# A change to a kernel

A Trainium2 kernel in raw Bass. Each change is traced through the code before it is run; then its result is given, and at the end why.

## The inputs

From the reference program:

~~~python
D_MODEL = 2048
BATCH = 1
SEQ = 256
DEPTH = 2
N_META = 16
BLOCK = 128
META_PAD = BLOCK - N_META
SB_HEADS = 8
SB_HEAD_DIM = 128
SB_W = SB_HEADS * SB_HEAD_DIM
MLA_HEADS = 8
Q_LORA = 512
KV_LORA = 256
NOPE_DIM = 128
ROPE_DIM = 64
V_DIM = 128
MLA_W = MLA_HEADS * V_DIM
ROPE_THETA = 10000.0
D_FF = 5632
CONV_W = 3
EPS = 1e-6
IN_WIDTHS = (SB_W, SB_W, SB_W, Q_LORA, KV_LORA, ROPE_DIM, D_MODEL, D_MODEL)
D_IN = SB_W * 3 + Q_LORA + KV_LORA + ROPE_DIM + 2 * D_MODEL
kernel_name = "hybrid_stickbreak_mla_convglu"
_drawn_inputs = setup_inputs
def setup_inputs(seed: int = 0) -> dict:
    key = jax.random.key(seed)
    ks = jax.random.split(key, 20)
    f32 = jnp.float32
    def nrm(k, shape, scale):
        return jax.random.normal(k, shape, f32) * scale
    def gain(k, shape):
        return 1.0 + 0.02 * jax.random.normal(k, shape, f32)
    return {
        "x": nrm(ks[0], (BATCH, SEQ, D_MODEL), 1.0),
        "meta_tokens": nrm(ks[1], (N_META, D_MODEL), 1.0),
        "norm_mix": gain(ks[2], (DEPTH, D_MODEL)),
        "w_in": nrm(ks[3], (DEPTH, D_MODEL, D_IN), D_MODEL ** -0.5),
        "q_norm": gain(ks[4], (DEPTH, Q_LORA)),
        "w_uq": nrm(ks[5], (DEPTH, Q_LORA, MLA_HEADS * (NOPE_DIM + ROPE_DIM)), Q_LORA ** -0.5),
        "kv_norm": gain(ks[6], (DEPTH, KV_LORA)),
        "w_ukv": nrm(ks[7], (DEPTH, KV_LORA, MLA_HEADS * (NOPE_DIM + V_DIM)), KV_LORA ** -0.5),
        "w_sb_out": nrm(ks[8], (DEPTH, SB_W, D_MODEL), SB_W ** -0.5),
        "w_mla_out": nrm(ks[9], (DEPTH, MLA_W, D_MODEL), MLA_W ** -0.5),
        "w_o": nrm(ks[10], (DEPTH, D_MODEL, D_MODEL), D_MODEL ** -0.5),
        "norm_ffn": gain(ks[11], (DEPTH, D_MODEL)),
        "w_up": nrm(ks[12], (DEPTH, D_MODEL, 2 * D_FF), D_MODEL ** -0.5),
        "conv_w": nrm(ks[13], (DEPTH, CONV_W, 2 * D_FF), CONV_W ** -0.5),
        "conv_b": nrm(ks[14], (DEPTH, 2 * D_FF), 0.02),
        "w_down": nrm(ks[15], (DEPTH, D_FF, D_MODEL), D_FF ** -0.5),
        "final_norm": gain(ks[16], (D_MODEL,)),
    }
def setup_inputs(seed=0):
    import zlib
    import numpy as np
    out = dict(_drawn_inputs(seed))
    spreads = {}
    factors = {'norm_mix': 4.095,
     'q_norm': 8.0,
     'kv_norm': 8.0,
     'norm_ffn': 2.799,
     'conv_b': 2.814,
     'final_norm': 2.895}
    for name, (base, spread) in spreads.items():
        noise = np.random.default_rng([zlib.crc32(name.encode()), seed]).standard_normal(out[name].shape)
        drawn = base * np.exp(spread * noise) if base else spread * noise
        out[name] = __import__('jax').numpy.asarray(drawn.astype(out[name].dtype))
    for name, factor in factors.items():
        out[name] = (out[name] * factor).astype(out[name].dtype)
    return out
~~~

## The kernel

This version passes the check below. Parts that the changes do not touch are left out, as marked.

~~~python
from contextlib import ExitStack
import numpy as np
import concourse.bass as bass
from concourse import mybir
F32 = mybir.dt.float32
F32R = mybir.dt.float32r
ALU = mybir.AluOpType
ACT = mybir.ActivationFunctionType
AX_X = mybir.AxisListType.X
P = 128
D_MODEL, SEQ, N_META, DEPTH = 2048, 256, 16, 2
HEADS, HEAD_DIM = 8, 128
# ... lines 13 to 15 left out
C = D_MODEL // P
CQ, CKV = Q_LORA // P, KV_LORA // P
FF = D_FF // P
PHASES = 2
FP = FF // PHASES
DK = FP // 2
# ... lines 22 to 24 left out
FULL, MINI, DOWN = (8, 8), (8, 4), (6, 5)
A_SLOTS = CQ + CKV + 1
B_SLOTS, B_UNITS = 4, 7
C_SLOTS, C_UNITS = 6, 8
# ... lines 29 to 40 left out
class Layer:
    def __init__(self, n):
# ... lines 43 to 47 left out
        slots = [A_SLOTS, B_SLOTS * HEADS, C_SLOTS * C // 2, C]
        units = [A_SLOTS, B_UNITS * HEADS, C_UNITS * C // 2, C]
        for _ in range(PHASES):
            slots += [2 * FP, 2 * C]
            units += [2 * FP, C]
        g = [n * sum(slots) + sum(slots[:i]) for i in range(len(slots) + 1)]
        u = [n * sum(units) + sum(units[:i]) for i in range(len(units) + 1)]
        self.slot_a, self.slot_b, self.slot_c, self.slot_d = g[:4]
        self.unit_a, self.unit_b, self.unit_c, self.unit_d = u[:4]
        self.slot_up, self.slot_down = g[4:8:2], g[5:8:2]
# ... lines 58 to 75 left out
def slot_sizes(g):
    for ly in LAYERS:
        if g < ly.slots:
            if ly.slot_b <= g < ly.slot_c and (g - ly.slot_b) % B_SLOTS == 3:
                return MINI
            if any(first <= g < first + 2 * C for first in ly.slot_down):
                return DOWN
            return FULL
def wait_above_zero(eng, sem, value):
    if not isinstance(value, int) or value > 0:
        eng.wait_ge(sem, value)
# ... lines 87 to 90 left out
def ahead(split, base, step, s, i):
    at = base + s + 2
    where = at + step * i
    sizes = slot_sizes(where) if isinstance(i, int) else slot_sizes(at + step)
    if sizes is None:
        return lambda e: None
    if isinstance(i, int):
        return lambda e: split(where, 0, 0, e, sizes)
    return lambda e: split(at, step, i, e, sizes)
def trunk(nc, xt, w_lat, w_qkv, w_mini, w_mix, w_out, w_up, w_down, vecs, consts, out):
    with ExitStack() as ctx:
        def sb(name, shape, dt):
            return ctx.enter_context(nc.sbuf_tensor(name, shape, dt))
        def sem(name):
            return ctx.enter_context(nc.semaphore(name))
        x = sb("x", [P, C, T], F32)
        xg_hi = sb("xg_hi", [P, C, T], F32R)
        xg_lo = sb("xg_lo", [P, C, T], F32R)
        act_r = sb("act_r", [P, 64, T], F32R)
        o_hi, o_lo = act_r[:, 0:16], act_r[:, 16:32]
        mg_hi, mg_lo = act_r[:, 32:48], act_r[:, 48:64]
        mid_hi, mid_lo = act_r[:, 0:FP], act_r[:, FP:2 * FP]
        lat_hi, lat_lo = act_r[:, 32:38], act_r[:, 38:44]
        q_hi, q_lo, k_hi, k_lo = (act_r[:, 44 + i] for i in range(4))
        qn_hi, qn_lo, kn_hi, kn_lo = (act_r[:, 48 + i] for i in range(4))
        qr_hi, qr_lo, kr_hi, kr_lo = (act_r[0:ROPE, 52 + i] for i in range(4))
        vflat = act_r[:, 56:64].rearrange("p a b -> p (a b)")
        sv_hi, sv_lo, mv_hi, mv_lo = (vflat[:, 384 * i:384 * (i + 1)] for i in range(4))
        prob_r = sb("prob_r", [P, 4 * SB_W], F32R)
# ... lines 120 to 126 stand in the diff
        ev = [tmp[:, 0, 0:T], tmp[:, 1, 0:T]]
        v_f, vm_f = tmp[:, 2, 0:T], tmp[:, 3, 0:T]
        rope_a, rope_b = tmp[0:ROPE, 4, 0:T], tmp[0:ROPE, 5, 0:T]
        att = sb("att", [P, 3 * SB_W], F32)
        sa, spf, prob = (att[:, SB_W * i:SB_W * (i + 1)] for i in range(3))
        con_f = att[:, 0:K_R]
        acc = sb("acc", [P, T], F32)
        acc_q, acc_kv = sa[:, 0:T], spf[:, 0:T]
        sq = sb("sq", [P, T], F32)
        ms = sb("ms", [P, T], F32)
        r_main = sb("r_main", [P, T], F32)
        r_q = sb("r_q", [P, T], F32)
        r_kv = sb("r_kv", [P, T], F32)
        rope_q = sb("rope_q", [P, T], F32)
        small = sb("small", [P, 12], F32)
        mx, nmx, sums, rs = (small[:, 3 * i:3 * i + 3] for i in range(4))
        vec = sb("vec", [P, V_FINAL + C], F32)
        con = sb("con", [P, P + P + T], F32)
        x_sq = tmp[:].rearrange("p a b -> p (a b)")[:, 0:4 * T].rearrange("p (k t) -> p k t", t=T)
        ident, ones, rope_t = con[:, 0:P], con[:, P:2 * P], con[:, 2 * P:2 * P + T]
        con_r = sb("con_r", [P, K_R], F32R)
        id_r, tri_r, none_r = con_r[:, 0:P], con_r[:, K_TRI:K_TRI + P], con_r[:, K_ONE:K_ONE + P]
        sbm_r, mlm_r = con_r[:, K_SBM:K_SBM + SB_W], con_r[:, K_MLM:K_MLM + MLA_W + 16]
        U0, U1, U2, SS, SM, PB, PV, VT = (
            ctx.enter_context(nc.psum_tensor(n, [P, 512], F32))
# ... lines 152 to 161 stand in the diff
        tile_hi = sem("tile_hi")
        tile_split = sem("tile_split")
        sq_done, sq_added = sem("sq_done"), sem("sq_added")
        ssq_summed, ms_ready, ln_done, r0_ready, newton, r_ready = (
            sem(n) for n in ("ssq_summed", "ms_ready", "ln_done", "r0_ready", "newton", "r_ready"))
        conr_ready, init_done = sem("conr_ready"), sem("init_done")
        lat_hi_done, lat_split = sem("lat_hi_done"), sem("lat_split")
        kr_parts, kr_f, kr_hi_done, kr_split = sem("kr_parts"), sem("kr_f"), sem("kr_hi_done"), sem("kr_split")
        ropeq_ready = sem("ropeq_ready")
        q_hi_done, q_split, k_hi_done, k_split = (sem(n) for n in ("q_hi_done", "q_split", "k_hi_done", "k_split"))
        qn_hi_done, qn_split, kn_hi_done, kn_split = (
            sem(n) for n in ("qn_hi_done", "qn_split", "kn_hi_done", "kn_split"))
        qr_f, qr_hi_done, qr_split = sem("qr_f"), sem("qr_hi_done"), sem("qr_split")
        sv_t, sv_hi_done, sv_split = sem("sv_t"), sem("sv_hi_done"), sem("sv_split")
        mv_t, mv_hi_done, mv_split = sem("mv_t"), sem("mv_hi_done"), sem("mv_split")
        sb_scores, sp_act, sp_f, sp_hi_done, sp_split = (
            sem(n) for n in ("sb_scores", "sp_act", "sp_f", "sp_hi_done", "sp_split"))
        sb_cum, w_f, w_hi_d, w_spl, sb_pv = (sem(n) for n in ("sb_cum", "w_f", "w_hi_d", "w_spl", "sb_pv"))
        mla_scores, mx_ready, nmx_ready, p_exp, rs_ready, p_norm, p_t = (
            sem(n) for n in ("mla_scores", "mx_ready", "nmx_ready", "p_exp", "rs_ready", "p_norm", "p_t"))
        p_hi_done, p_split, mla_pv = sem("p_hi_done"), sem("p_split"), sem("mla_pv")
        osb_hi, osb_split = sem("osb_hi"), sem("osb_split")
        om_hi, om_split = sem("om_hi"), sem("om_split")
        gate_ready = sem("gate_ready")
        mg_f, mg_hi_done, mg_split = sem("mg_f"), sem("mg_hi_done"), sem("mg_split")
        acc_zero = sem("acc_zero")
        cv0, cv1, cv2 = sem("conv_tap0"), sem("conv_tap1"), sem("conv_tap2")
        silu_done = sem("silu_done")
        mid_f, mid_hi_done, mid_split = sem("mid_f"), sem("mid_hi_done"), sem("mid_split")
        gain_done, y_ready, y_pool = sem("gain_done"), sem("y_ready"), sem("y_pool")
        def scale_part(eng, part):
            tiles = slice(4 * part, 4 * part + 4)
            r = r_main[:, N_META:T].rearrange("p (o t) -> p o t", o=1).to_broadcast([P, 4, SEQ])
            return eng.tensor_tensor(x[:, tiles, N_META:T], x[:, tiles, N_META:T], r, ALU.mult).then_inc(
                y_pool if part == 3 else y_ready, 1)
# ... lines 197 to 219 stand in the diff
            for ly in LAYERS:
# ... lines 221 to 244 stand in the diff
                sp.dma_start(out[:, tiles], x[:, tiles, N_META:T]).then_inc(stored, 16)
            sp.wait_ge(stored, 64)
        @block.tensor
        def _(pe):
            def mm3(dst, a, b, start, stop):
                pe.matmul(dst, a[0], b[0], start=start, stop=False, skip_group_check=True)
                pe.matmul(dst, a[0], b[1], start=False, stop=False, skip_group_check=True)
                return pe.matmul(dst, a[1], b[0], start=False, stop=stop, skip_group_check=True)
            def half(base, step, i, e):
                pe.wait_ge(w_split, 2 * base + e + 1 + 2 * step * i)
                return (2 * base + e) % 4
            def bank_free(base, step, i, back=2):
                wait_above_zero(pe, unit_evac, base + 1 - back + step * i)
            def weights(b, t):
                return ws_hi[:, b, t, :], ws_lo[:, b, t, :]
            def unit(ly, bank, slot, unit0, step, ustep, i, src, lo_col, first_wait=None, sizes=FULL, back=2):
                bank_free(unit0, ustep, i, back)
                k = 0
                for e in range(2):
                    b = half(slot, step, i, e)
                    for t in range(sizes[e]):
                        if first_wait:
                            first_wait(k)
                        last = mm3(bank[:, 0:T - lo_col], weights(b, t), (src[0][:, k, lo_col:T], src[1][:, k, lo_col:T]),
                                   start=k == 0, stop=k == sum(sizes) - 1)
                        k += 1
                    last.then_inc(w_used, 1)
            def ssq(norm, squares, lo_col, *parts):
# ... lines 273 to 279 left out
            def latents(ly):
                for s in range(A_SLOTS):
# ... lines 282 to 285 left out
                    unit(ly, A_BANKS[s], ly.slot_a + s, ly.unit_a + s, 0, 0, 0, (xg_hi, xg_lo),
                         ly.qs if s < CQ else 0, wait, back=2 if s < 2 else 3)
                    if s == (1 if ly.n == 0 else 0):
                        if ly.n == 0:
                            pe.wait_ge(ones_loaded, 16)
# ... lines 291 to 294 left out
            def project(ly, h, s):
                if s < 3:
                    unit(ly, U[s % 2], ly.slot_b + s, ly.unit_b + s, B_SLOTS, B_UNITS, h, (xg_hi, xg_lo),
# ... lines 298 to 300 left out
                for u, (bank, l0, nk, lo_col) in enumerate(((U1, 0, CQ, ly.qs), (U0, 0, CQ, ly.qs), (PB, CQ, CKV, 0), (U2, CQ, CKV, 0))):
# ... lines 302 to 307 left out
                    if u % 2 == 0:
                        b, t = half(ly.slot_b + 3, B_SLOTS, h, u // 2), 0
# ... lines 310 to 315 left out
            def sb_score(ly, h):
                tiles, width = ly.sb_tiles()
# ... lines 318 to 321 left out
                for k0, kn, q0, qn, col in tiles:
# ... lines 323 to 325 left out
            def turn(bank, src, tiles, done):
                for i, (k0, kn) in enumerate(tiles):
                    last = pe.transpose(bank[0:kn, P * i:P * i + P], src[:, k0:k0 + kn], ident)
# ... lines 329 to 337 left out
            def mla_score(ly, h):
# ... lines 339 to 342 left out
                t0 = M_T0 + (16 if ly.last else 0)
                pe.matmul(SM[:, 0:M_T0], id_r, mlm_r[:, 0:M_T0], start=True, stop=False, skip_group_check=True)
                pe.matmul(SM[:, M_T0:MLA_W], id_r, mlm_r[:, t0:t0 + 16], start=False, stop=False, skip_group_check=True)
# ... lines 346 to 351 left out
            def sb_cumsum(ly, h):
                tiles, _ = ly.sb_tiles()
                pe.wait_ge(sp_split, ly.head + h + 1)
                for a, (_, kn, q0, _, col) in enumerate(tiles):
                    for k0b, knb, q0b, qnb, colb in tiles[a:]:
# ... lines 357 to 370 left out
            def mla_turn(ly, h):
                pe.wait_ge(p_norm, 3 * (ly.head + h + 1))
                tiles = ly.mla_tiles()
                for b, (k, q) in enumerate(((1, 1), (1, 2), (2, 2))):
                    k0, col = MLA_TILES[k][0], tiles[q][3]
                    pe.transpose(PB[:, P * b:P * b + P], prob[:, col + k0:col + k0 + P], ident)
                for q0, qn, _, col in tiles:
# ... lines 378 to 389 left out
            def mix_pair(ly, i, between=(None, None, None)):
                slot, un = ly.slot_c, ly.unit_c
                for s in range(4):
                    unit(ly, U[s % 2], slot + s, un + s, C_SLOTS, C_UNITS, i, (xg_hi, xg_lo), ly.qs,
# ... lines 394 to 396 left out
                for s in range(4):
                    pe.wait_ge((osb_split, om_split)[s % 2], ly.head + HEADS)
                    bank_free(un + 4 + s, C_UNITS, i)
                    b = half(slot + 4 + s // 2, C_SLOTS, i, s % 2)
# ... lines 401 to 412 left out
            for ly in LAYERS:
# ... lines 414 to 439 left out
                with pe.Fori(0, C // 2) as i:
                    for s in range(2):
                        wait = (lambda k: pe.wait_ge(mg_split, C * ly.n + k + 1)) if s == 0 else None
                        unit(ly, U[s], ly.slot_d + s, ly.unit_d + s, 2, 2, i, (mg_hi, mg_lo), ly.qs, wait)
                for ph in range(PHASES):
                    def up_pair(j, with_ssq=False):
                        for s in range(2):
                            wait = (lambda k: pe.wait_ge(tile_split, ly.xs + k + 1)) if s == 0 else None
                            unit(ly, U[s], ly.slot_up[ph] + s, ly.unit_up[ph] + s, 2, 2, j, (xg_hi, xg_lo), ly.qs, wait)
                            if with_ssq and s == 0:
                                ssq(ly.norm + 3, ly.sq + CQ + CKV + C, ly.qs)
                    if ph == 0:
                        up_pair(0, True)
                        with pe.Fori(1, FP) as j:
                            up_pair(j)
                    else:
                        with pe.Fori(0, FP) as j:
                            up_pair(j)
                    with pe.Fori(0, C // 2) as i:
                        for s in range(2):
                            m = s
                            bank_free(ly.unit_down[ph] + m, 2, i)
                            k = 0
                            for half_n in range(4):
                                slot = ly.slot_down[ph] + 2 * m + half_n // 2
                                b = half(slot, 4, i, half_n % 2)
                                for t in range(DOWN[half_n % 2]):
                                    if s == 0:
                                        pe.wait_ge(mid_split, FF * ly.n + FP * ph + k + 1)
                                    last = mm3(U[m][:, 0:T - ly.fo], weights(b, t),
                                               (mid_hi[:, k, ly.fo:T], mid_lo[:, k, ly.fo:T]), k == 0, k == FP - 1)
                                    k += 1
                                last.then_inc(w_used, 1)
            ssq(4 * DEPTH, LAYERS[-1].sq + CQ + CKV + 2 * C, N_META)
        @block.scalar
# ... lines 475 to 486 stand in the diff
            def tile_gain(m, col, ready, count, lo_col):
                act.wait_ge(ready, count)
                act.activation(xg_hi[:, m, lo_col:T], x[:, m, lo_col:T], ACT.Copy,
                               scale=vec[:, bass.ds(m + col, 1)]).then_inc(tile_hi, 1)
            def inv_rms(norm, dst, lo_col):
                act.wait_ge(ms_ready, norm + 1)
                act.activation(dst[:, lo_col:T], ms[:, lo_col:T], ACT.Ln).then_inc(ln_done, 1)
                act.wait_ge(ln_done, norm + 1)
                act.activation(dst[:, lo_col:T], dst[:, lo_col:T], ACT.Exp, scale=-0.5).then_inc(r0_ready, 1)
            def before_q(ly, h):
                _, w = ly.sb_tiles()
                H = ly.head + h
                act.wait_ge(sb_scores, H + 1)
                act.activation(sa[:, 0:w], SS[:, 0:w], ACT.Abs).then_inc(sp_act, 1)
                act.wait_ge(sp_act, 3 * H + 1)
                act.activation(sa[:, 0:w], sa[:, 0:w], ACT.Exp, scale=-1.0).then_inc(sp_act, 1)
                act.wait_ge(sp_act, 3 * H + 2)
                act.activation(sa[:, 0:w], sa[:, 0:w], ACT.Ln, bias=1.0).then_inc(sp_act, 1)
                hi(sp_hi[:, 0:w], spf[:, 0:w], sp_f, H + 1, sp_hi_done)
                ahead(w_half, ly.slot_b, B_SLOTS, 3, h)(1)
            def after_q(ly, h, W):
                _, w = ly.sb_tiles()
                H = ly.head + h
                act.wait_ge(nmx_ready, H + 1)
                for i, (q0, qn, kn, col) in enumerate(ly.mla_tiles()):
                    last = act.activation(prob[0:qn, col:col + kn], SM[0:qn, col:col + kn], ACT.Exp,
                                          bias=nmx[0:qn, i:i + 1], accum_out=sums[0:qn, i:i + 1])
                last.then_inc(p_exp, 1)
# ... lines 515 to 519 left out
            def after_k(ly, h):
# ... lines 521 to 523 left out
                act.activation(pb_hi, PB[:, 0:384], ACT.Copy).then_inc(p_hi_done, 1)
            def after_v(ly, h):
                hi(o_hi[:, h + HEADS, ly.qs:T], PV[:, 0:T - ly.qs], mla_pv, ly.head + h + 1, om_hi)
            def project(ly, h, s, between=None):
                H = ly.head + h
                W = ahead(w_half, ly.slot_b, B_SLOTS, s, h)
# ... lines 530 to 541 left out
                    hi(qn_hi[:, ly.qs:T], ev[0][:, ly.qs:T], unit_evac, u + 4, qn_hi_done)
                    hi(qr_hi[:, ly.qs:T], rope_a[:, ly.qs:T], qr_f, H + 1, qr_hi_done)
                    W(0)
                    hi(sv_hi, VT[:, 0:384], sv_t, H + 1, sv_hi_done)
                    hi(kn_hi, ev[1], unit_evac, u + 6, kn_hi_done)
            def head(ly, h):
                before_q(ly, h - 1)
                project(ly, h, 0, after_q)
                project(ly, h, 1)
                after_k(ly, h - 1)
                project(ly, h, 2)
                after_v(ly, h - 1)
                project(ly, h, 3)
            def mix_pair(ly, i, tail=None):
                if tail is not None:
                    before_q(ly, tail)
                for s in range(C_SLOTS):
                    W = ahead(w_half, ly.slot_c, C_SLOTS, s, i)
                    W(0)
                    if tail is not None and s == 0:
                        after_q(ly, tail, W)
                    else:
                        W(1)
                    if s < 4:
                        act.wait_ge(unit_evac, ly.unit_c + s + 1 + C_UNITS * i)
                        act.activation(tmp[:, s, ly.qs:T], tmp[:, s, ly.qs:T], ACT.Sigmoid).then_inc(gate_ready, 1)
                    else:
                        hi(mg_hi[:, 2 * i + s - 4, ly.qs:T], tmp[:, 6, ly.qs:T], mg_f, C * ly.n + s - 3 + 2 * i, mg_hi_done)
# ... lines 570 to 577 stand in the diff
                    tile_gain(m, V_MIX, x_loaded[part], 16, 0)
                if part == 1:
                    w_half(0, 0, 0, 1, FULL)
            w_half(1, 0, 0, 0, FULL)
            act.activation(x_sq, x[:, 8:12], ACT.Square).then_inc(x_squared, 1)
            w_half(1, 0, 0, 1, FULL)
            act.wait_ge(x_summed, 1)
            act.activation(x_sq, x[:, 12:16], ACT.Square).then_inc(x_squared, 1)
            act.wait_ge(vec_rest, 16)
# ... lines 587 to 598 stand in the diff
                        act.wait_ge(unit_evac, ly.unit_a + s + 1)
                        act.activation(lat_hi[:, s, lo_col:T], ev[s % 2][:, lo_col:T], ACT.Copy,
# ... lines 601 to 607 stand in the diff
                project(ly, 0, 2)
                inv_rms(ly.norm + 2, r_kv, 0)
                project(ly, 0, 3)
                looped(act, 1, HEADS, lambda h: head(ly, h))
                mix_pair(ly, 0, HEADS - 1)
                looped(act, 1, C // 2, lambda i: mix_pair(ly, i))
                def residual(i, slot0, count, unit0, col):
                    for mm in range(2):
                        for s in range(count):
                            W = ahead(w_half, slot0 + count * mm, 2 * count, s, i)
                            W(0)
                            W(1)
                            if s == count - 1 and col == V_FINAL:
                                m = 2 * i + mm
                                act.wait_ge(sq_done, ly.sq + CQ + CKV + C + m + 1)
                                act.activation(x[:, m, N_META:T], x[:, m, N_META:T], ACT.Copy,
                                               scale=vec[:, bass.ds(m + col, 1)]).then_inc(gain_done, 1)
                            elif s == count - 1 and col is not None:
                                tile_gain(2 * i + mm, col, unit_evac, unit0 + mm + 1 + 2 * i, ly.qs)
                looped(act, 0, C // 2, lambda i: residual(i, ly.slot_d, 1, ly.unit_d, ly.vec + V_FFN))
                for ph in range(PHASES):
                    def mid(j):
                        hi(mid_hi[:, j, ly.fo:T], tmp[:, 6, ly.fo:T], mid_f, FF * ly.n + FP * ph + j + 1, mid_hi_done)
                    def up_pair(j, first=False):
                        pair = FF * ly.n + FP * ph + j
                        for s in range(2):
                            W = ahead(w_half, ly.slot_up[ph], 2, s, j)
                            W(0)
                            if s == 0 and not first:
                                mid(j - 1)
                            if first and ph == 0 and s == 0:
                                act.preload_act_table_set("natural_log_exp_and_others")
                                inv_rms(ly.norm + 3, r_main, ly.qs)
                            W(1)
                            cw = ly.vec + V_CONV + (2 * FP * ph + s) * (CONV_W + 1)
                            act.wait_ge(unit_evac, ly.unit_up[ph] + s + 1 + 2 * j)
                            act.activation(tmp[:, 2 + s, ly.fo:T], tmp[:, s, 0:T - ly.fo], ACT.Identity,
                                           bias=vec[:, bass.ds(cw + 3 + 8 * j, 1)],
                                           scale=vec[:, bass.ds(cw + 8 * j, 1)]).then_inc(cv0, 1)
                            if s == 0:
                                act.wait_ge(cv2, 2 * pair + 1)
                                act.activation(tmp[:, 4, ly.fo:T], tmp[:, 2, ly.fo:T], ACT.Silu).then_inc(silu_done, 1)
                    up_pair(0, True)
# ... lines 651 to 656 stand in the diff
        def _(dve):
# ... lines 658 to 665 stand in the diff
                dve.tensor_tensor(dst, src, part.bitcast(F32), ALU.subtract).then_inc(done, 1)
            def lo_gain(dst, src, gain, part, ready, count, done):
                dve.wait_ge(ready, count)
                dve.scalar_tensor_tensor(out=dst, in0=src, scalar=gain, in1=part.bitcast(F32),
                                         op0=ALU.mult, op1=ALU.subtract).then_inc(done, 1)
            def tile_lo(m, col, count, lo_col):
                lo_gain(xg_lo[:, m, lo_col:T], x[:, m, lo_col:T], vec[:, bass.ds(m + col, 1)],
                        xg_hi[:, m, lo_col:T], tile_hi, count, tile_split)
            def inv_rms(norm, dst, features, lo_col):
                v, r, t = ms[:, lo_col:T], dst[:, lo_col:T], tmp[:, 6, lo_col:T]
                dve.wait_ge(ssq_summed, norm + 1)
                dve.tensor_scalar(v, U2[:, 0:T - lo_col], 1.0 / features, EPS, ALU.mult, ALU.add).then_inc(ms_ready, 1)
                dve.wait_ge(r0_ready, norm + 1)
                dve.tensor_tensor(t, r, r, ALU.mult).then_inc(newton, 1)
                dve.wait_ge(newton, 3 * norm + 1)
                dve.tensor_tensor(t, t, v, ALU.mult).then_inc(newton, 1)
                dve.wait_ge(newton, 3 * norm + 2)
                dve.tensor_scalar(t, t, -0.5, 1.5, ALU.mult, ALU.add).then_inc(newton, 1)
                dve.wait_ge(newton, 3 * norm + 3)
                dve.tensor_tensor(r, r, t, ALU.mult).then_inc(r_ready, 1)
                dve.wait_ge(r_ready, norm + 1)
            def leave(dst, bank, factor, used, lo_col, scale=None):
                dve.wait_ge(w_used, used)
                src, r = bank[:, 0:T - lo_col], factor[:, lo_col:T]
                if scale is None:
                    dve.tensor_tensor(dst, src, r, ALU.mult).then_inc(unit_evac, 1)
                else:
                    dve.scalar_tensor_tensor(out=dst, in0=src, scalar=scale, in1=r,
                                             op0=ALU.mult, op1=ALU.mult).then_inc(unit_evac, 1)
            def before_q(ly, h):
# ... lines 696 to 701 left out
                ahead(w_half, ly.slot_b, B_SLOTS, 3, h)(1)
# ... lines 703 to 726 left out
            def project(ly, h, s, between=None):
                H, qs = ly.head + h, ly.qs
                W = ahead(w_half, ly.slot_b, B_SLOTS, s, h)
                used = 2 * (ly.slot_b + s) + 2 * B_SLOTS * h
# ... lines 731 to 768 left out
            def mix_pair(ly, i, tail=None):
                qs, tiles = ly.qs, C * ly.n + 2 * i
                if tail is not None:
                    before_q(ly, tail)
                for s in range(C_SLOTS):
                    W = ahead(w_half, ly.slot_c, C_SLOTS, s, i)
                    used = 2 * (ly.slot_c + s) + 2 * C_SLOTS * i
# ... lines 776 to 783 left out
                    else:
                        dve.wait_ge(gate_ready, 2 * (tiles + m) + 2)
# ... lines 786 to 788 left out
                        dve.wait_ge(unit_evac, ly.unit_c + 6 + 2 * m + C_UNITS * i)
                        dve.tensor_tensor(tmp[:, 6, qs:T], tmp[:, 4, qs:T], tmp[:, 5, qs:T], ALU.add).then_inc(mg_f, 1)
                        W(1)
                        lo(mg_lo[:, 2 * i + m, qs:T], tmp[:, 6, qs:T], mg_hi[:, 2 * i + m, qs:T],
                           mg_hi_done, tiles + m + 1, mg_split)
                    if tail is not None and s in (1, 2):
                        (after_k, after_v)[s - 1](ly, tail)
            dve.memset(small[:], 1.0)
            dve.memset(VT[:], 0.0).then_inc(init_done, 1)
            w_half(0, 0, 0, 0, FULL)
            dve.wait_ge(vec_head, 16)
            for part in range(4):
                dve.wait_ge(x_loaded[part], 16)
                for m in range(4 * part, 4 * part + 4):
                    tile_lo(m, V_MIX, m + 1, 0)
                if part == 1:
                    w_half(0, 0, 0, 1, FULL)
            w_half(1, 0, 0, 0, FULL)
            for e in range(2):
                dve.wait_ge(x_squared, e + 1)
                dve.tensor_reduce((ms, r_q)[e][:], x_sq.rearrange("p k t -> p t k"), AX_X, ALU.add).then_inc(x_summed, 1)
                if e == 0:
                    w_half(1, 0, 0, 1, FULL)
            dve.wait_ge(vec_rest, 16)
            dve.wait_ge(con_loaded, 16)
            for ly in LAYERS:
                qs = ly.qs
                for s in range(A_SLOTS):
                    W = ahead(w_half, ly.slot_a, 0, s, 0)
# ... lines 818 to 823 stand in the diff
                        if s >= 2:
                            dve.wait_ge(sq_done, ly.sq + s - 1)
                        leave(ev[s % 2][:, c:T], A_BANKS[s], r_main, used, c)
                        g = ly.vec + V_Q + s
                        lo_gain(lat_lo[:, s, c:T], ev[s % 2][:, c:T], vec[:, g:g + 1], lat_hi[:, s, c:T],
                                lat_hi_done, (CQ + CKV) * ly.n + s + 1, lat_split)
                    else:
                        dve.wait_ge(w_used, used)
                        dve.tensor_tensor(rope_a, U2[0:ROPE, 0:T], rope_t[0:ROPE], ALU.mult)
                        dve.tensor_tensor(rope_b, U2[ROPE:P, 0:T], rope_t[ROPE:P], ALU.mult).then_inc(unit_evac, 1)
                        dve.wait_ge(unit_evac, ly.unit_a + A_SLOTS)
                        dve.tensor_tensor(rope_a, rope_a, rope_b, ALU.add).then_inc(kr_parts, 1)
# ... lines 836 to 842 stand in the diff
                inv_rms(ly.norm + 1, r_q, Q_LORA, qs)
                dve.scalar_tensor_tensor(out=rope_q[:, qs:T], in0=rope_t[:, qs:T], scalar=MLA_SCALE, in1=r_q[:, qs:T],
                                         op0=ALU.mult, op1=ALU.mult).then_inc(ropeq_ready, 1)
                project(ly, 0, 2)
                inv_rms(ly.norm + 2, r_kv, KV_LORA, 0)
                dve.wait_ge(ropeq_ready, ly.n + 1)
                project(ly, 0, 3)
                looped(dve, 1, HEADS, lambda h: head(ly, h))
                mix_pair(ly, 0, HEADS - 1)
                looped(dve, 1, C // 2, lambda i: mix_pair(ly, i))
                def residual(i, slot0, count, unit0, lo_col, col, tiles):
                    for mm in range(2):
                        for s in range(count):
                            W = ahead(w_half, slot0 + count * mm, 2 * count, s, i)
                            W(0)
                            if s == count - 1:
                                m = 2 * i + mm
                                dve.wait_ge(w_used, 2 * (slot0 + count * (mm + 1)) + 4 * count * i)
                                dve.tensor_tensor(x[:, m, lo_col:T], U[mm][:, 0:T - lo_col], x[:, m, lo_col:T],
                                                  ALU.add).then_inc(unit_evac, 1)
                            W(1)
                            if s == count - 1 and col is not None:
                                tile_lo(m, col, tiles + m + 1, ly.qs)
                looped(dve, 0, C // 2, lambda i: residual(i, ly.slot_d, 1, ly.unit_d, qs, ly.vec + V_FFN, ly.xs))
                if ly.fo == 0:
                    dve.memset(tmp[:, 0:2, 0:CONV_W - 1], 0.0)
                c0 = qs - ly.fo + CONV_W - 1
                for ph in range(PHASES):
                    fo, n = ly.fo, T - ly.fo
                    def mid(j):
                        lo(mid_lo[:, j, fo:T], tmp[:, 6, fo:T], mid_hi[:, j, fo:T], mid_hi_done,
                           FF * ly.n + FP * ph + j + 1, mid_split)
                    def up_pair(j, first=False):
                        pair = FF * ly.n + FP * ph + j
                        for s in range(2):
                            W = ahead(w_half, ly.slot_up[ph], 2, s, j)
# ... lines 879 to 881 left out
                            if first and ph == 0 and s == 0:
                                inv_rms(ly.norm + 3, r_main, D_MODEL, qs)
                            leave(tmp[:, s, c0:c0 + T - qs], U[s], r_main, 2 * (ly.slot_up[ph] + s) + 2 + 4 * j, qs)
                            W(1)
                            cw = ly.vec + V_CONV + (2 * FP * ph + s) * (CONV_W + 1)
# ... lines 887 to 897 left out
                    col = LAYERS[ly.n + 1].vec + V_MIX if ph == PHASES - 1 and not ly.last else None
                    looped(dve, 0, C // 2, lambda i: residual(i, ly.slot_down[ph], 2, ly.unit_down[ph], ly.fo, col, ly.xs + C))
# ... lines 900 to 904 left out
        def _(pool):
# ... lines 906 to 909 left out
            def square(acc, src, count, lo_col, ready, ready_count):
                pool.wait_ge(ready, ready_count)
                pool.tensor_tensor(sq[:, lo_col:T], src, src, ALU.mult).then_inc(sq_done, 1)
# ... lines 913 to 961 left out
def kernel(x, meta_tokens, norm_mix, w_in, q_norm, w_uq, kv_norm, w_ukv, w_sb_out, w_mla_out, w_o,
           norm_ffn, w_up, conv_w, conv_b, w_down, final_norm):
    import concourse.bacc as bacc
    from concourse.bass_utils import run_bass_kernel_spmd
    (x, meta_tokens, norm_mix, w_in, q_norm, w_uq, kv_norm, w_ukv, w_sb_out, w_mla_out, w_o, norm_ffn, w_up,
     conv_w, conv_b, w_down, final_norm) = (np.asarray(a) for a in (
         x, meta_tokens, norm_mix, w_in, q_norm, w_uq, kv_norm, w_ukv, w_sb_out, w_mla_out, w_o, norm_ffn, w_up,
         conv_w, conv_b, w_down, final_norm))
# ... lines 970 to 975 left out
    def tiles(w, starts):
        return np.stack([_packed(w, s + ar(P)) for s in starts], 1)
    uq, ukv = ROPE + HEAD_DIM, 2 * HEAD_DIM
    arrays = {
        "xt": np.concatenate([meta_tokens, x[0]], 0).T.reshape(C, P, T).swapaxes(0, 1),
        "w_lat": np.concatenate([tiles(w_in, [c_q + P * i for i in range(CQ)] + [c_kv + P * i for i in range(CKV)]),
                                 _packed(w_in, k_rope + turned)[:, None]], 1),
        "w_qkv": np.stack([tiles(w_in, [width * s + P * h for s in range(3)]) for h in range(HEADS)], 1),
        "w_mini": np.stack([np.concatenate([
            _packed(w_uq, uq * h + ar(P)), _packed(w_uq, uq * h + P + turned),
            _packed(w_ukv, ukv * h + ar(P)), _packed(w_ukv, ukv * h + P + ar(P))], -2) for h in range(HEADS)], 1),
        "w_mix": np.stack([np.stack([
# ... lines 988 to 990 left out
        "w_out": tiles(w_o, [P * m for m in range(C)]),
        "w_upp": np.stack([tiles(w_up, [P * j, D_FF + P * j]) for j in range(FF)], 1),
        "w_dn": tiles(w_down, [P * m for m in range(C)]),
        "consts": _constants(),
    }
    arrays["w_mix"] = arrays["w_mix"].reshape(DEPTH, C // 2, C_SLOTS, P, 16, P)[:, :, [0, 1, 3, 4, 2, 5]]
    arrays["w_out"] = arrays["w_out"].reshape(DEPTH, C // 2, 2, P, 16, P)
    arrays["w_upp"] = arrays["w_upp"].reshape(DEPTH, PHASES, FP, 2, P, 16, P)
    arrays["w_dn"] = arrays["w_dn"].reshape(DEPTH, C, P, PHASES, 2, DK, P).transpose(0, 3, 1, 4, 2, 5, 6)
# ... lines 1000 to 1011 left out
    order = ["xt", "w_lat", "w_qkv", "w_mini", "w_mix", "w_out", "w_upp", "w_dn", "vecs", "consts"]
# ... lines 1013 to 1017 left out
~~~

## The check

Each version is built for the chip and then run in the instruction-level simulator with its race detector on. The run must end, and the outputs must be finite and agree with the reference within bounds. A version can fail by a data race, a semaphore race, a deadlock, NaN or inf, wrong values, a read of memory that it has not written, or a refusal by the build. The simulator fills memory that was never written with NaN and refuses most reads of bytes that still belong to an earlier tile.

## Change 1, to the kernel above

~~~diff
--- before.py
+++ after.py
@@ -120,7 +120,7 @@
         sp_hi, sp_lo, w_hi, w_lo = (prob_r[:, SB_W * i:SB_W * (i + 1)] for i in range(4))
         pa_hi, pa_lo = prob_r[0:16, 0:T], prob_r[0:16, T:2 * T]
         pb_hi, pb_lo = prob_r[:, 2 * T:2 * T + 384], prob_r[:, 2 * T + 384:2 * T + 768]
-        raw = sb("raw", [P, 2, 16, P], F32)
+        raw = sb("raw", [P, 4, 8, P], F32)
         ws_hi = sb("ws_hi", [P, 4, 8, P], F32R)
         ws_lo = sb("ws_lo", [P, 4, 8, P], F32R)
         tmp = sb("tmp", [P, 7, T + 4], F32)
@@ -152,10 +152,10 @@
             for n in ("U0", "U1", "U2", "SS", "SM", "PB", "PV", "VT"))
         U = [U0, U1]
         A_BANKS = [U0, U1, PB, U0, U1, PB, U2]
-        raw_full = [sem("raw_full0"), sem("raw_full1")]
+        raw_full = [sem(f"raw_full{i}") for i in range(4)]
         x_loaded = [sem(f"x_loaded{i}") for i in range(4)]
-        first_half, vec_head, vec_rest, ones_loaded, con_loaded, conr_loaded, stored = (
-            sem(n) for n in ("first_half", "vec_head", "vec_rest", "ones_loaded", "con_loaded", "conr_loaded", "stored"))
+        vec_head, vec_rest, ones_loaded, con_loaded, conr_loaded, stored = (
+            sem(n) for n in ("vec_head", "vec_rest", "ones_loaded", "con_loaded", "conr_loaded", "stored"))
         x_squared, x_summed = sem("x_squared"), sem("x_summed")
         w_hi_done, w_split, w_used = sem("w_hi_done"), sem("w_split"), sem("w_used")
         unit_evac = sem("unit_evac")
@@ -197,23 +197,27 @@
         block = ctx.enter_context(nc.Block())
         @block.sync
         def _(sp):
-            def load(base, step, i, src, tiles):
-                if base >= 2:
-                    sp.wait_ge(w_split, 2 * base - 2 + 2 * step * i)
-                dst = raw[:, base % 2, 0:tiles, :]
-                sp.dma_start(dst, src).then_inc(raw_full[base % 2], 16)
+            def load_half(base, step, i, e, src, sizes):
+                n = 2 * base + e
+                if n >= 4:
+                    sp.wait_ge(w_split, n - 3 + 2 * step * i)
+                tiles = slice(sizes[0] * e, sizes[0] * e + sizes[e])
+                sp.dma_start(raw[:, n % 4, 0:sizes[e], :], src[:, tiles, :]).then_inc(raw_full[n % 4], 16)
+            def load(base, step, i, src, sizes=FULL):
+                for e in range(2):
+                    load_half(base, step, i, e, src, sizes)
             def load_x(part):
                 tiles = slice(4 * part, 4 * part + 4)
                 sp.dma_start(x[:, tiles], xt[:, tiles]).then_inc(x_loaded[part], 16)
-            sp.dma_start(raw[:, 0, 0:8], w_lat[0, 0, :, 0:8]).then_inc(first_half, 16)
+            load_half(0, 0, 0, 0, w_lat[0, 0], FULL)
             sp.dma_start(vec[:, 0:V_CONV], vecs[:, 0:V_CONV]).then_inc(vec_head, 16)
             load_x(0)
             load_x(1)
-            sp.dma_start(raw[:, 0, 8:16], w_lat[0, 0, :, 8:16]).then_inc(raw_full[0], 16)
+            load_half(0, 0, 0, 1, w_lat[0, 0], FULL)
             load_x(2)
             load_x(3)
             sp.dma_start(con[:, 0:2 * P], consts[:, K_POS - P:K_ROPE]).then_inc(ones_loaded, 16)
-            load(1, 0, 0, w_lat[0, 1], 16)
+            load(1, 0, 0, w_lat[0, 1])
             sp.dma_start(con[:, 2 * P:], consts[:, K_ROPE:K_ALL]).then_inc(con_loaded, 16)
             sp.dma_start(con_f, consts[:, 0:K_R]).then_inc(conr_loaded, 16)
             sp.dma_start(vec[:, V_CONV:V_FINAL + C], vecs[:, V_CONV:V_FINAL + C]).then_inc(vec_rest, 16)
@@ -221,24 +225,24 @@
                 n = ly.n
                 for s in range(A_SLOTS):
                     if ly.slot_a + s >= 2:
-                        load(ly.slot_a + s, 0, 0, w_lat[n, s], 16)
+                        load(ly.slot_a + s, 0, 0, w_lat[n, s])
                 with sp.Fori(0, HEADS) as h:
                     for s in range(3):
-                        load(ly.slot_b + s, B_SLOTS, h, w_qkv[n, h, s], 16)
-                    load(ly.slot_b + 3, B_SLOTS, h, w_mini[n, h], sum(MINI))
+                        load(ly.slot_b + s, B_SLOTS, h, w_qkv[n, h, s])
+                    load(ly.slot_b + 3, B_SLOTS, h, w_mini[n, h], MINI)
                 with sp.Fori(0, C // 2) as i:
                     for s in range(C_SLOTS):
-                        load(ly.slot_c + s, C_SLOTS, i, w_mix[n, i, s], 16)
+                        load(ly.slot_c + s, C_SLOTS, i, w_mix[n, i, s])
                 with sp.Fori(0, C // 2) as i:
                     for s in range(2):
-                        load(ly.slot_d + s, 2, i, w_out[n, i, s], 16)
+                        load(ly.slot_d + s, 2, i, w_out[n, i, s])
                 for ph in range(PHASES):
                     with sp.Fori(0, FP) as j:
                         for s in range(2):
-                            load(ly.slot_up[ph] + s, 2, j, w_up[n, ph, j, s], 16)
+                            load(ly.slot_up[ph] + s, 2, j, w_up[n, ph, j, s])
                     with sp.Fori(0, C) as m:
                         for s in range(2):
-                            load(ly.slot_down[ph] + s, 2, m, w_down[n, ph, m, s], DK)
+                            load(ly.slot_down[ph] + s, 2, m, w_down[n, ph, m, s], DOWN)
             for part in range(4):
                 tiles = slice(4 * part, 4 * part + 4)
                 sp.wait_ge(y_ready if part < 3 else y_pool, part + 1 if part < 3 else 1)
@@ -475,12 +479,10 @@
         def _(act):
             def w_half(slot, step, i, e, sizes):
                 n = 2 * slot + e
-                act.wait_ge(raw_full[slot % 2], 16 * (slot // 2 + 1) + 8 * step * i)
+                act.wait_ge(raw_full[n % 4], 16 * (n // 4 + 1) + 8 * step * i)
                 if n >= 4:
                     act.wait_ge(w_used, n - 3 + 2 * step * i)
-                t0 = sizes[0] * e
-                act.activation(ws_hi[:, n % 4, 0:sizes[e]], raw[:, slot % 2, t0:t0 + sizes[e]],
-                               ACT.Copy).then_inc(w_hi_done, 1)
+                act.activation(ws_hi[:, n % 4, 0:sizes[e]], raw[:, n % 4, 0:sizes[e]], ACT.Copy).then_inc(w_hi_done, 1)
             def hi(dst, src, ready, count, done):
                 act.wait_ge(ready, count)
                 act.activation(dst, src, ACT.Copy).then_inc(done, 1)
@@ -570,8 +572,7 @@
                     if tail is not None and s in (1, 2):
                         (after_k, after_v)[s - 1](ly, tail)
             act.preload_act_table_set("natural_log_exp_and_others")
-            act.wait_ge(first_half, 16)
-            act.activation(ws_hi[:, 0], raw[:, 0, 0:8], ACT.Copy).then_inc(w_hi_done, 1)
+            w_half(0, 0, 0, 0, FULL)
             act.wait_ge(vec_head, 16)
             for part in range(4):
                 for m in range(4 * part, 4 * part + 4):
@@ -587,12 +588,11 @@
             act.wait_ge(conr_loaded, 16)
             act.activation(con_r[:], con_f, ACT.Copy).then_inc(conr_ready, 1)
             for ly in LAYERS:
-                if ly.n:
-                    act.preload_act_table_set("natural_log_exp_and_others")
                 for s in range(A_SLOTS):
                     W = ahead(w_half, ly.slot_a, 0, s, 0)
                     W(0)
                     if s == 0:
+                        W(1)
                         inv_rms(ly.norm, r_main, 0)
                     if s < A_SLOTS - 1:
                         lo_col = ly.qs if s < CQ else 0
@@ -601,7 +601,8 @@
                                        scale=vec[:, ly.vec + V_Q + s:ly.vec + V_Q + s + 1]).then_inc(lat_hi_done, 1)
                     else:
                         hi(kr_hi, rope_a, kr_f, ly.n + 1, kr_hi_done)
-                    W(1)
+                    if s:
+                        W(1)
                 project(ly, 0, 0)
                 project(ly, 0, 1)
                 inv_rms(ly.norm + 1, r_q, ly.qs)
@@ -651,6 +652,8 @@
                     looped(act, 1, FP, up_pair)
                     mid(FP - 1)
                     col = None if ph < PHASES - 1 else V_FINAL if ly.last else LAYERS[ly.n + 1].vec + V_MIX
+                    if ph == PHASES - 1:
+                        act.preload_act_table_set("natural_log_exp_and_others")
                     looped(act, 0, C // 2, lambda i: residual(i, ly.slot_down[ph], 2, ly.unit_down[ph], col))
             inv_rms(4 * DEPTH, r_main, N_META)
         @block.vector
@@ -658,8 +661,7 @@
             def w_half(slot, step, i, e, sizes):
                 n = 2 * slot + e
                 dve.wait_ge(w_hi_done, n + 1 + 2 * step * i)
-                t0 = sizes[0] * e
-                dve.tensor_tensor(ws_lo[:, n % 4, 0:sizes[e]], raw[:, slot % 2, t0:t0 + sizes[e]],
+                dve.tensor_tensor(ws_lo[:, n % 4, 0:sizes[e]], raw[:, n % 4, 0:sizes[e]],
                                   ws_hi[:, n % 4, 0:sizes[e]].bitcast(F32), ALU.subtract).then_inc(w_split, 1)
             def lo(dst, src, part, ready, count, done):
                 dve.wait_ge(ready, count)
@@ -818,6 +820,7 @@
                     used = 2 * (ly.slot_a + s) + 2
                     W(0)
                     if s == 0:
+                        W(1)
                         inv_rms(ly.norm, r_main, D_MODEL, 0)
                     if s < A_SLOTS - 1:
                         c = qs if s < CQ else 0
@@ -836,7 +839,8 @@
                         dve.wait_ge(kr_parts, ly.n + 1)
                         dve.tensor_tensor(rope_a, rope_a, r_main[0:ROPE], ALU.mult).then_inc(kr_f, 1)
                         lo(kr_lo, rope_a, kr_hi, kr_hi_done, ly.n + 1, kr_split)
-                    W(1)
+                    if s:
+                        W(1)
                 dve.wait_ge(sq_done, ly.sq + CQ + CKV)
                 project(ly, 0, 0)
                 project(ly, 0, 1)
~~~

### Trace

1. The diff, in order:
- `raw` goes from [P,2,16,P] to [P,4,8,P].
- `raw_full` grows to four semaphores, and `first_half` goes.
- SP gets `load_half`/`load`; `load` takes a size pair instead of a tile count.
- Every SP load call is rewritten, MINI and DOWN ones included.
- ACT `w_half` waits `raw_full[n % 4]` and reads `raw[:, n % 4]`.
- ACT's first half goes through `w_half`.
- The layer-1 table preload goes. In ACT `W(1)` at s == 0 moves before `inv_rms`.
- A preload is added before the last phase's down residual.
- DVE `w_half` reads `raw[:, n % 4]`, and its `W(1)` at s == 0 moves too.

2. Space. Old `raw`: 2·16·128·4 = 16384 bytes per partition. New: 4·8·128·4 = 16384. The semaphores change by +2 −1. The largest half is 8 tiles, which fits the 8-tile buffer exactly; MINI is (8,4) and DOWN is (6,5).

3. Is a raw buffer overwritten too soon? `sp.wait_ge(w_split, n - 3 + 2 * step * i)` guards the reuse of buffer n % 4, last held by half n−4. DVE's `w_half` is the only place that increments `w_split`, one per half in slot order, so half n−4 brings it to n−3. For n=4 the value is 1, after half 0. DVE itself waits `w_hi_done` ≥ n+1 before reading, so ACT's read of the same half lies behind `w_split` as well. Both readers are covered.

4. Do the ACT counts match? The wait is `16 * (n // 4 + 1) + 8 * step * i`. Half 0 gives 16 on sem 0; half 5 gives 32 on sem 1, and halves 1 and 5 have posted 32. One iteration of `step` slots has 2·step halves, hence step/2 per semaphore, 8·step in value, which needs an even step. The steps are 4, 6, 2, 2 and, for down, 4 on ACT and 2 on SP. All are even, so n % 4 also stays fixed across a loop.

5. Layer 1 starts at an odd slot. Slots per layer: 7 + 32 + 48 + 16 + 2·(44+32) = 255, so slot_a = 255 and n = 510, 510 % 4 = 2. Halves on sem 2 through 510 are 2, 6, ..., 510, which is 128 of them; 510 // 4 + 1 = 128. Middle trip: layer 0, slot_b = 7, s=0, h=3: n=14, buffer 2, wait 16·4 + 8·4·3 = 160. The absolute half is 14+24 = 38, and 38 // 4 + 1 = 10, times 16 = 160. Last down pair of layer 0: slots 253 and 254, halves 506 to 509; the final half has buffer 1 and count 128 on sem 1. The arithmetic holds.

6. Down loop: SP uses `Fori(0, C) as m` with step 2; PE and ACT use step 4 over C//2. SP at m=3, s=1: slot_down + 7. ACT at i=1, mm=1, s=1 reaches slot_down + 3 + 4, and `ahead` adds two to what it splits. The numbering is the same. Each slot brings source tiles 0:6 and 6:11, and PE's k runs 6, 5, 6, 5 = 22 = FP.

7. Source slices: `src[:, tiles, :]` of `w_mini[n, h]` covers 0:8 and 8:12. The packed tensor has 4+4+2+2 = 12 tiles. `w_lat[0, 0]` sliced 0:8 and 8:16 equals the old explicit slices. The destination begins at tile 0 of its own buffer and both readers take `0:sizes[e]`, so the dropped `t0` is replaced on both sides.

8. Can two loads in flight share one semaphore? The Trainium skill's DMA page warns that a later DMA's engine completions can fill an earlier one's count. Load n+4 waits `w_split` ≥ n+1, which follows DVE, then ACT, then ACT's wait for load n reaching its full 16. Hence at most one load per `raw_full` semaphore is in flight. The opening halves 0 to 3 are on four different semaphores.

9. Removed `first_half`: its only printed waiter was the replaced ACT pair. `w_half(0, 0, 0, 0, FULL)` waits `raw_full[0]` ≥ 16, has n < 4 so no `w_used` wait, and increments `w_hi_done` to 1. DVE's first call waits for 1. Half 1 then waits `raw_full[1]` ≥ 16, posted by SP after `load_x(1)` with no wait ahead of it.

10. Does the moved `W(1)` close a cycle in layer 0? At s=0 it splits slot 2, e=1, n=5: ACT waits `raw_full[1]` ≥ 32 and `w_used` ≥ 2. SP issues half 5 after `w_split` ≥ 2, reached during the prologue. PE raises `w_used` to 2 in unit 0, which needs halves 0 and 1, the tile splits and a free bank; all precede this point on ACT and DVE. PE's ssq comes after unit 1, which needs `w_split` 4, also from the prologue. Nothing in units 0 and 1 needs `inv_rms`.

11. Layer 1: n = 2·257 + 1 = 515, `w_used` ≥ 512. PE's unit for slot 255 raises it to 512 before the ssq at s == 0. That unit needs `w_split` 512, which the last down residual's look-ahead brings, the `tile_split` of that residual, and `unit_evac` ≥ unit_a − 1, past already. DVE's `W(1)` waits `w_hi_done` 516, given by ACT's own moved call before its `inv_rms`. Both engines moved together, so order per half is still e=0, e=1.

12. Did anything rely on the old place of `W(1)` after the s=0 latent? `ev[0]` is rewritten at s=2 behind `sq_done`, and its ACT reader is behind `lat_hi_done` in `lo_gain`. `ws_hi` writes keep `w_used` ≥ n−3 and `ws_lo` writes follow `w_hi_done`. `W(1)` touches no `ms`, `r_main` or `tmp`.

13. Table sets: the new preload stands after `mid(FP - 1)`, so the last Silu is past. The residual uses only Copy, which the skill's ScalarE page puts in every set; then `inv_rms` uses Ln and Exp, both in the named set. Layer 1's `before_q` uses Abs, Exp and Ln. That page also says the compiler back end puts a load before each activation that needs one, so losing the layer-1 preload need not leave a wrong table. The body of `looped` is left out and cannot be examined.

14. Weighing: no count, buffer or order comes out wrong. The riskiest new access is SP's write of `raw[:, n % 4]` one half earlier than a whole slot would be freed; `sp.wait_ge(w_split, n - 3 + 2 * step * i)` closes it. What remains open is how the builder treats the dynamic source slices and the preload before a loop. The forecast is a pass.

Verdict before the run: it passes the check (chance of passing: 92 in 100).

### Result

The version passed the check.

## Why change 1 passed

A near version failed with a data race:

~~~text
RaceCondition: Single-core race (core 0)
WRITE(raw) without proper synchronization with prior op READ(raw) which is Activation instruction #702, but this WRITE is only synchronized with Activation instructions through #701. The current op is SDMA packets on HWDGE queue of SP (qSPDynamicHW) engines 0,1,2,3,4,5,6,7,8,9,10,11,12,13,14,15 (#367 on engine 0).
Prior Instruction I-7017 : ACT Activation wait:S[w_used]>=352 out=[dt.float32r@ws_hi_set+3072:[[4096, 128], [1, 640]]] in=[dt.float32@raw_set+2816:[[4096, 128], [1, 640]], 0, 1, 0] func=ActivationFunctionType.Copy  update:S[w_hi_done]++1
[cut]
~~~

From that version to this one (the hunks that bear on the fault; 2 others are left out):

~~~diff
--- before.py
+++ after.py
@@ -121,5 +121,5 @@
         pa_hi, pa_lo = prob_r[0:16, 0:T], prob_r[0:16, T:2 * T]
         pb_hi, pb_lo = prob_r[:, 2 * T:2 * T + 384], prob_r[:, 2 * T + 384:2 * T + 768]
-        raw = sb("raw", [P, 2, 16, P], F32)
+        raw = sb("raw", [P, 4, 8, P], F32)
         ws_hi = sb("ws_hi", [P, 4, 8, P], F32R)
         ws_lo = sb("ws_lo", [P, 4, 8, P], F32R)
@@ -203,5 +203,5 @@
                     sp.wait_ge(w_split, n - 3 + 2 * step * i)
                 tiles = slice(sizes[0] * e, sizes[0] * e + sizes[e])
-                sp.dma_start(raw[:, base % 2, tiles, :], src[:, tiles, :]).then_inc(raw_full[n % 4], 16)
+                sp.dma_start(raw[:, n % 4, 0:sizes[e], :], src[:, tiles, :]).then_inc(raw_full[n % 4], 16)
             def load(base, step, i, src, sizes=FULL):
                 for e in range(2):
@@ -483,7 +483,5 @@
                 if n >= 4:
                     act.wait_ge(w_used, n - 3 + 2 * step * i)
-                t0 = sizes[0] * e
-                act.activation(ws_hi[:, n % 4, 0:sizes[e]], raw[:, slot % 2, t0:t0 + sizes[e]],
-                               ACT.Copy).then_inc(w_hi_done, 1)
+                act.activation(ws_hi[:, n % 4, 0:sizes[e]], raw[:, n % 4, 0:sizes[e]], ACT.Copy).then_inc(w_hi_done, 1)
             def hi(dst, src, ready, count, done):
                 act.wait_ge(ready, count)
@@ -664,6 +662,5 @@
                 n = 2 * slot + e
                 dve.wait_ge(w_hi_done, n + 1 + 2 * step * i)
-                t0 = sizes[0] * e
-                dve.tensor_tensor(ws_lo[:, n % 4, 0:sizes[e]], raw[:, slot % 2, t0:t0 + sizes[e]],
+                dve.tensor_tensor(ws_lo[:, n % 4, 0:sizes[e]], raw[:, n % 4, 0:sizes[e]],
                                   ws_hi[:, n % 4, 0:sizes[e]].bitcast(F32), ALU.subtract).then_inc(w_split, 1)
             def lo(dst, src, part, ready, count, done):
~~~

The easiest break is a half load that overwrites bytes another half still owns. SP's guard `sp.wait_ge(w_split, n - 3 + 2 * step * i)` proves only that halves through n−4 are split. That suffices because `raw[:, n % 4, 0:sizes[e], :]` puts half n where only half n−4 lay, and both readers use the same address.

The near version kept this wait but wrote `raw[:, base % 2, tiles, :]`, so the place of a half depended on its sizes. With DOWN = (6, 5), the second half fills tiles 6 to 10; the next FULL first half fills tiles 0 to 7. The message fits: the read at raw_set+2816 is 2048 + 6·128, and 640 elements are 5 tiles. `w_used` ≥ 352 gives n = 355, slot 177, the next-to-last slot of layer 0's first down phase, which spans 147 to 178. The colliding write is likely half 358, slot 179 of the following up phase: it waits for `w_split` ≥ 355, which covers half 354 and not 355. Tiles 6 and 7 overlap.

MINI = (8, 4) splits at tile 8, as FULL does, so that boundary makes no such overlap. The deciding rule, that where a wait is the only guard of a load it must cover every earlier compute read of the bytes overwritten, comes from the code's counts and the message.

The trace in hindsight. The forecast was right. Step 3 decided it: it matched the wait to `raw` buffer n % 4 and followed `w_split` back through both the DVE and the ACT reads. Step 2 showed that each half fits its buffer, and step 7 that the dropped `t0` is replaced on both sides. The trace did not spell out the DOWN to FULL boundary, but the private buffers cover it. Step 13 could not see `looped`. The pass settles, for the simulator, the doubts left in step 14 about the source slices and the moved preload; it says nothing about the chip.

To carry over. When a load guard is loosened from whole slots to halves of unequal size, work out the exact tile range of each half at every change of size pair, and check that the wait covers every half those tiles overlap.
